# A change to a kernel

A Trainium2 kernel in Tile. Each change is traced through the code before it is run; then its result is given, and at the end why.

## The inputs

From the reference program:

~~~python
D_MODEL = 1024
BATCH = 1
SEQ = 1024
DEPTH = 1
CHUNK = 64
MIX_WIDTH = D_MODEL
M_WIDTH = MIX_WIDTH // 2
M_HEADS = 4
M_HD = M_WIDTH // M_HEADS
M_CONV = 4
R_WIDTH = MIX_WIDTH - M_WIDTH
R_HD = 64
R_HEADS = R_WIDTH // R_HD
R_DECAY_LR = 64
R_A_LR = 64
R_G_LR = 128
M_SIZES = (M_WIDTH, M_WIDTH, M_WIDTH, M_WIDTH, M_HEADS, M_HEADS)
R_SIZES = (R_WIDTH, R_WIDTH, R_WIDTH, R_DECAY_LR, R_A_LR, R_G_LR)
M_COLS = sum(M_SIZES)
R_COLS = sum(R_SIZES)
IN_COLS = M_COLS + R_COLS
X_HEADS = 4
X_HD = D_MODEL // X_HEADS
N_MEM = 256
N_EXPERTS = 32
TOP_K = 4
D_FF = D_MODEL
SWIGLU_LIMIT = 7.0
SWIGLU_ALPHA = 1.702
MOE_BLOCK = 128
LN_EPS = 1e-5
HEAD_NORM_EPS = 1e-5
RWKV_GN_EPS = 64e-5
DN_ALPHA = (2 * DEPTH) ** 0.25
DN_BETA = (8 * DEPTH) ** -0.25
kernel_name = 'hybrid_mlstm_rwkv7_moe_encoder'
~~~

The reference program's inputs, by name, type and shape:

~~~text
x: float32 [1, 1024, 1024]
mem: float32 [1, 256, 1024]
ln0_g: float32 [1024]
ln0_b: float32 [1024]
w_in: float32 [1, 1024, 3848]
m_conv_w: float32 [1, 4, 1024]
m_conv_b: float32 [1, 1024]
m_ig_b: float32 [1, 4]
m_fg_b: float32 [1, 4]
m_norm_g: float32 [1, 512]
r_mu: float32 [1, 1792]
r_w0: float32 [1, 512]
r_w2: float32 [1, 64, 512]
r_a0: float32 [1, 512]
r_a2: float32 [1, 64, 512]
r_g2: float32 [1, 128, 512]
r_kk: float32 [1, 512]
r_ka: float32 [1, 512]
r_rk: float32 [1, 512]
r_gn_g: float32 [1, 512]
r_gn_b: float32 [1, 512]
w_out: float32 [1, 1024, 1024]
ln1_g: float32 [1, 1024]
ln1_b: float32 [1, 1024]
x_wq: float32 [1, 1024, 1024]
x_wkv: float32 [1, 1024, 2048]
x_wo: float32 [1, 1024, 1024]
ln2_g: float32 [1, 1024]
ln2_b: float32 [1, 1024]
moe_wr: float32 [1, 1024, 32]
moe_br: float32 [1, 32]
moe_w1: float32 [1, 32, 1024, 2048]
moe_b1: float32 [1, 32, 2048]
moe_w2: float32 [1, 32, 1024, 1024]
moe_b2: float32 [1, 32, 1024]
ln3_g: float32 [1, 1024]
ln3_b: float32 [1, 1024]
~~~

## The kernel

This version passes the check below. Parts that the changes do not touch are left out, as marked.

~~~python
import math
from contextlib import contextmanager
import concourse.bass as bass
import concourse.tile as tile
from concourse import mybir
from concourse.masks import make_identity
F32 = mybir.dt.float32
F32R = mybir.dt.float32r
BF16 = mybir.dt.bfloat16
I32 = mybir.dt.int32
AF = mybir.ActivationFunctionType
ALU = mybir.AluOpType
AX = mybir.AxisListType
PSUM = bass.MemoryType.PSUM
DRAM = bass.MemoryType.DRAM
P = 128
S = 1024
D = 1024
NT = S // P
KT = D // P
DN_ALPHA = 2.0 ** 0.25
# ... lines 22 to 30 left out
def make_ctx(nc, tc, const, psum):
    K = Ctx()
    K.nc, K.tc, K.const = nc, tc, const
    K.ident = const.tile([P, P], F32, name="ident")
    make_identity(nc, K.ident)
    K.eps = const.tile([P, 4], F32, name="eps")
# ... lines 37 to 41 left out
class Order:
# ... lines 43 to 58 left out
    def when(self, condition):
        last = dict(self._last)
# ... lines 61 to 65 left out
    def either(self, condition, then, other):
        last = dict(self._last)
# ... lines 68 to 92 left out
    def add(self, rank, gen, delay=0.0):
# ... lines 94 to 123 left out
class Model:
# ... lines 125 to 129 left out
    def add(self, rank, gen, delay=0.0):
# ... lines 131 to 163 left out
        self.last = max(self.last, t)
    def start(self, t):
        return t[2] if t[4] is None else max(t[2], self.rings[t[4]][0])
    def run(self):
        self.order.watch = self
        while self.tasks:
# ... lines 170 to 194 left out
            else:
                wait = self.last + HOP if self.last > self.now else self.now + r[1]
# ... lines 197 to 206 left out
    K.nc.scalar.copy(out=hi, in_=src)
    K.nc.vector.tensor_tensor(out=lo, in0=src, in1=hi, op=ALU.subtract)
# ... lines 209 to 211 left out
    for row, name, n in ((R_MU, "r_mu", 14), (R_CB, "m_conv_b", 8), (R_MG, "m_norm_g", 4),
                         (R_W0, "r_w0", 4), (R_A0, "r_a0", 4), (R_KK, "r_kk", 4),
                         (R_KA, "r_ka", 4), (R_RK, "r_rk", 4), (R_GG, "r_gn_g", 4),
                         (R_GB, "r_gn_b", 4)):
# ... lines 216 to 218 left out
    ps = psum.tile([P, 512], F32, name="cc_ps", tag="tp")
    nc.tensor.transpose(out=ps[:, :N_ROWS], in_=raw, identity=K.ident[:N_ROWS, :N_ROWS])
    K.cc = K.const.tile([P, N_ROWS], F32, name="cc")
    nc.vector.tensor_copy(K.cc, ps[:, :N_ROWS])
    K.omu = K.const.tile([P, 14], F32, name="omu")
    nc.vector.tensor_scalar(out=K.omu, in0=K.cc[:, R_MU:R_MU + 14], scalar1=-1.0, scalar2=1.0,
                            op0=ALU.mult, op1=ALU.add)
    K.oka = K.const.tile([P, 4], F32, name="oka")
# ... lines 227 to 230 left out
    K.nc.sync.dma_start(out=t, in_=ap.rearrange("(o n) -> o n", o=1).broadcast_to([P, n]))
# ... lines 232 to 242 left out
def layer_norm(K, pool, out, xin, g, b, eps_col=0):
# ... lines 244 to 249 left out
    rs = pool.tile([P, 2], F32, name="ln_rs", tag="ln_rs", bufs=4)
# ... lines 251 to 256 left out
def transpose_split(K, psum, src, hT, lT, col):
    nc = K.nc
    for q in range(2):
        ps = psum.tile([P, 512], F32, name="tp", tag="tp", bufs=2)
        for j in range(4):
            k = q * 4 + j
            nc.tensor.transpose(out=ps[:, j * P:(j + 1) * P], in_=src[:, k * P:(k + 1) * P],
                                identity=K.ident)
# ... lines 265 to 267 left out
    nc.tensor.matmul(out, ah, bh, start=start, stop=False)
    nc.tensor.matmul(out, ah, bl, start=False, stop=False)
    nc.tensor.matmul(out, al, bh, start=False, stop=stop)
def rstd_steps(T, out, var, eps, eps_col):
    K, nc = T.K, T.nc
# ... lines 273 to 280 left out
def norm_rows(T, x, st=None):
# ... lines 282 to 289 left out
    rs = T.tile([P, 2], "ln_rs", 3)
# ... lines 291 to 302 left out
    def __init__(self, K, pool, w, c0, raws=3, bufs=3):
# ... lines 304 to 308 left out
        nc.scalar.copy(out=self.h, in_=raw)
        nc.vector.tensor_tensor(out=self.l, in0=raw, in1=self.h, op=ALU.subtract)
def proj_cm(K, ps, W, xh, xl, n=512, ks=range(KT)):
# ... lines 312 to 320 left out
def phase_ln0(K, A, h_d, hTh, hTl, pool, psum):
    plain, xs = K.nc, []
    K.nc = nc = Order(K.tc, plain, ("tensor", "scalar", "vector", "gpsimd"))
    nc.scalar.preload_act_table_set("natural_log_exp_and_others")
    for i in range(NT):
        xs.append(pool.tile([P, D], F32, name="xt", tag="xt", bufs=NT))
# ... lines 327 to 330 left out
    def tile_of(i):
# ... lines 332 to 337 left out
        rs = pool.tile([P, 3], F32, name="ln_rs", tag="ln_rs", bufs=NT)
# ... lines 339 to 358 left out
            ps = psum.tile([P, 512], F32, name="tp", tag="tp", bufs=2)
# ... lines 360 to 369 left out
    K.nc = plain
# ... lines 371 to 378 left out
    K.headones = const.tile([P, P], F32, name="headones")
# ... lines 380 to 382 left out
    K.fc = const.tile([P, 4, NT], F32, name="fc")
    K.mask3 = const.tile([P, 3, P], F32, name="mask3")
# ... lines 385 to 388 left out
    K.maskb = const.tile([P, 4, P], BF16, name="maskb")
# ... lines 390 to 392 left out
    K.identb = const.tile([P, P], BF16, name="identb")
    nc.vector.tensor_copy(K.identb, K.ident)
    K.bsel = const.tile([4, 4, P], F32, name="bsel")
# ... lines 396 to 398 left out
    K.ones4 = const.tile([4, P], F32, name="ones4")
    nc.gpsimd.memset(K.ones4, 1.0)
    K.bselb = const.tile([96, 4, P], BF16, name="bselb")
# ... lines 402 to 404 left out
    K.onesb = const.tile([96, P], BF16, name="onesb")
    nc.gpsimd.memset(K.onesb, 1.0)
    K.gub = const.tile([96, S], BF16, name="gub")
    K.gwb = const.tile([96, S], BF16, name="gwb")
class Mixer:
    def __init__(self, K, A, O, hTh, hTl, wpool, psum):
        self.K, self.A, self.O = K, A, O
        self.hTh, self.hTl, self.wpool, self.psum = hTh, hTl, wpool, psum
        self.w_in = A["w_in"][0]
    def tmp(self, rows=P):
# ... lines 415 to 417 left out
        ps = self.psum.tile([P, S], F32, name="pj", tag="pj")
# ... lines 419 to 425 left out
        K, A, nc, pool = self.K, self.A, self.K.nc, self.pool
# ... lines 427 to 437 left out
    def rwkv_pair(self, p):
        K, O, nc, pool, psum, tmp, proj = self.K, self.O, self.K.nc, self.pool, self.psum, self.tmp, self.proj
# ... lines 440 to 445 left out
        gT = tmp()
        for h2 in range(2):
# ... lines 448 to 461 left out
        for h2 in range(2):
# ... lines 463 to 514 left out
        for h2 in range(2):
            hs = slice(h2 * 512, (h2 + 1) * 512)
            bp = psum.tile([P, 512], F32, name="ax", tag="ax")
# ... lines 518 to 532 left out
    def gates(self):
        K, A, nc, pool, psum, tmp = self.K, self.A, self.K.nc, self.pool, self.psum, self.tmp
# ... lines 535 to 543 left out
        ps = psum.tile([P, S], F32, name="pj", tag="pj")
# ... lines 545 to 581 left out
        K.ge = K.const.tile([P, NT, 3, 4], F32, name="ge")
        for h in range(2):
            ps = psum.tile([P, 4, 96], F32, name="gps", tag="ax")
            for c in range(4):
                nc.tensor.transpose(out=ps[:, c, :], in_=G[:, (h * 4 + c) * P:(h * 4 + c + 1) * P],
                                    identity=K.ident[:96, :96])
# ... lines 588 to 595 left out
        ps = psum.tile([P, 32], F32, name="aps", tag="ax")
        nc.tensor.matmul(ps, K.ones4, abd.rearrange("p a b -> p (a b)"), start=True, stop=True)
        K.ga = K.const.tile([P, 4, NT], F32, name="ga")
        nc.vector.tensor_copy(K.ga, ps.rearrange("p (a b) -> p a b", a=4))
    def mlstm_heads(self):
        K, O, nc, pool = self.K, self.O, self.K.nc, self.pool
# ... lines 602 to 613 left out
        K, O, nc, tmp = self.K, self.O, self.K.nc, self.tmp
# ... lines 615 to 639 left out
        K, O, nc = self.K, self.O, self.K.nc
# ... lines 641 to 664 left out
    def inverse_pair(self, p, td, pool):
# ... lines 666 to 669 left out
        TT = pool.tile([P, NU, P], F32, name="TT", tag="TT", bufs=2)
# ... lines 671 to 693 left out
        nc.scalar.copy(out=Wt[32:64], in_=wps[32:64])
        nc.scalar.copy(out=Wt[96:128], in_=wps[96:128])
# ... lines 696 to 702 left out
        nc.scalar.mul(out=TT[0:32, :, 32:64], in_=xps[0:32], mul=-1.0)
        nc.scalar.mul(out=TT[64:96, :, 96:128], in_=xps[64:96], mul=-1.0)
        nc.scalar.mul(out=Tc64[32:64, :, 0:32], in_=xps[32:64], mul=-1.0)
# ... lines 706 to 724 left out
    def run(self, dr):
        K, tc = self.K, self.K.tc
        with tc.tile_pool(reuse_waits="tile", name="projr", bufs=1) as self.pool:
# ... lines 728 to 737 left out
        with tc.tile_pool(reuse_waits="tile", name="projm", bufs=1) as self.pool, tc.tile_pool(reuse_waits="tile", name="inv", bufs=1) as inv:
# ... lines 739 to 745 left out
        K.nc = plain
# ... lines 747 to 750 left out
class Chunks:
    def __init__(self, K, A, O, h_d, h1_d):
        self.K, self.A, self.O, self.h_d, self.h1_d = K, A, O, h_d, h1_d
    def run(self):
        K, A, tc = self.K, self.A, self.K.tc
        plain = K.nc
        with tc.tile_pool(reuse_waits="tile", name="che", bufs=1, side="right") as self.early, tc.tile_pool(reuse_waits="tile", name="ch", bufs=1) as pool, tc.tile_pool(reuse_waits="tile", name="chp", bufs=1, space=PSUM) as psum:
# ... lines 758 to 777 left out
        K.nc = plain
    def tile(self, shape, name, bufs, dt=F32):
        return (self.early if name in EARLY else self.pool).tile(shape, dt, name=name, tag=name, bufs=bufs)
    def bank(self, tag, bufs, shape=(P, 512)):
        return self.psum.tile(list(shape), F32, name=tag, tag=tag, bufs=bufs)
# ... lines 783 to 786 left out
    def load_r(self, c):
        B = self.r[c] = Ctx()
# ... lines 789 to 796 left out
    def load_m(self, c):
        B = self.m[c] = Ctx()
# ... lines 799 to 801 left out
        K, nc = self.K, self.nc
# ... lines 803 to 818 left out
        K, nc = self.K, self.nc
# ... lines 820 to 855 left out
    def chain(self):
        K, nc = self.K, self.nc
        heads = [(p, i, slice((2 * p + i) * 64, (2 * p + i + 1) * 64)) for p in range(4) for i in range(2)]
        self.load_t(0)
        for c in range(NT):
            yield lambda: self.prepared >= c
            B, first, Z, ar, TT = self.r[c], c == 0, self.Z, self.ar[c], self.TT[c]
# ... lines 863 to 882 left out
            yp = from_state(1)
# ... lines 884 to 896 left out
            if c < NT - 1:
# ... lines 898 to 904 left out
                if not first:
# ... lines 906 to 908 left out
            y2 = self.bank("rc", 2)
# ... lines 910 to 921 left out
    def rwkv_out(self, c, y):
        K, nc = self.K, self.nc
# ... lines 924 to 927 left out
        nc.vector.tensor_tensor(out=y, in0=y, in1=st[:, 0].unsqueeze(2).broadcast_to([P, 8, 64]), op=ALU.subtract)
# ... lines 929 to 935 left out
        nc.vector.tensor_tensor(out=y, in0=y, in1=st[:, 2].unsqueeze(2).broadcast_to([P, 8, 64]), op=ALU.mult)
        yield 0.0, 1.0
        yield "tp"
        tp = self.bank("tp", 1, (P, 4, P))
        yf = y.rearrange("p a b -> p (a b)")
        for p in range(4):
            nc.tensor.transpose(out=tp[:, p], in_=yf[:, p * P:(p + 1) * P], identity=K.ident)
        mx = self.tile([P, 4, P], "mxr", 1)
        for p in range(4):
            nc.scalar.activation(out=mx[:, p], in_=tp[:, p], func=AF.Identity, scale=K.cc[:, R_GG + p:R_GG + p + 1],
                                 bias=K.cc[:, R_GB + p:R_GB + p + 1])
# ... lines 947 to 954 left out
    def mlstm(self):
        K, nc, ge = self.K, self.nc, self.K.ge
        for c in range(NT):
            yield lambda: self.chained >= c - 2
            B, first, tcs = self.m[c], c == 0, slice(c * P, (c + 1) * P)
            yield "tp"
            va = self.tile([P, 4, 129], "va", 1)
            tp = self.bank("tp", 1, (P, 4, P))
            for h in range(4):
                nc.tensor.transpose(out=tp[:, h], in_=B.v[:, h], identity=K.ident)
            nc.gpsimd.memset(va[:, :, 128:129], 1.0)
            nc.scalar.copy(out=va[:, :, 0:128], in_=tp)
            wb = self.tile([96, 4, P], "wb", 1, BF16)
            nc.gpsimd.tensor_tensor(out=wb, in0=K.bselb, in1=K.gwb[:, tcs].unsqueeze(1).broadcast_to([96, 4, P]),
                                    op=ALU.mult)
            if c < NT - 1:
                wv = self.tile([P, 4, 129], "wv", 1)
                nc.gpsimd.tensor_tensor(out=wv, in0=va, in1=ge[:, c, 2, :].unsqueeze(2).broadcast_to([P, 4, 129]),
# ... lines 973 to 976 left out
            tp = self.bank("tp", 1, (P, 4, P))
            for h in range(4):
                nc.tensor.transpose(out=tp[:, h], in_=B.k[:, h], identity=K.ident)
            nc.scalar.copy(out=kt, in_=tp)
            yield 0.5, 0.0, 1.0
            yield "m"
            ep = self.bank("m", 2)
            flat = lambda t: t.rearrange("p a b -> p (a b)")
            nc.tensor.matmul(ep, K.gub[:, tcs], flat(K.bselb), start=True, stop=False)
            nc.tensor.matmul(ep, K.onesb, flat(wb), start=False, stop=False)
            nc.tensor.matmul(ep, K.identb, flat(K.maskb), start=False, stop=True)
# ... lines 988 to 991 left out
            sp = self.bank("m", 2)
# ... lines 993 to 999 left out
            for g in range(2):
                gs = slice(2 * g, 2 * g + 2)
                if not first:
                    yield "m"
                    o2 = self.bank("m", 2, (P, 2, 129))
# ... lines 1005 to 1011 left out
                o1 = self.bank("m", 2, (P, 2, 129))
# ... lines 1013 to 1015 left out
                if first:
                    nc.scalar.copy(out=num[:, gs], in_=o1)
# ... lines 1018 to 1020 left out
            if c < NT - 1:
                self.load_m(c + 1)
                for g in range(2):
                    yield "m"
                    dp = self.bank("m", 2, (P, 2, 129))
# ... lines 1026 to 1028 left out
                    if first:
# ... lines 1030 to 1037 left out
    def mlstm_out(self, c, num):
        K, nc = self.K, self.nc
# ... lines 1040 to 1051 left out
        rs = self.tile([P, 3, 4], "mrs", 2)
        nc.vector.tensor_tensor(out=rs[:, 2], in0=mv[:, :, 1], in1=r, op=ALU.mult)
        nc.vector.tensor_tensor(out=rs[:, 2], in0=rs[:, 2], in1=r, op=ALU.mult)
        yield 0.0, 2.0
        yield from rstd_steps(self, rs[:, 0], rs[:, 2], 1e-5, 0)
        nc.vector.tensor_tensor(out=rs[:, 0], in0=rs[:, 0], in1=r, op=ALU.mult)
        nc.vector.scalar_tensor_tensor(out=rs[:, 1], in0=mv[:, :, 0], scalar=-1.0, in1=rs[:, 0], op0=ALU.mult,
# ... lines 1059 to 1061 left out
        for h in range(4):
            nc.scalar.activation(out=hs[:, h], in_=num[:, h, 0:128], func=AF.Identity, scale=rs[:, 0, h:h + 1],
                                 bias=rs[:, 1, h:h + 1])
        yield 0.0, 1.0
        yield "tp"
        tp = self.bank("tp", 1, (P, 4, P))
        for h in range(4):
            nc.tensor.transpose(out=tp[:, h], in_=hs[:, h], identity=K.ident)
# ... lines 1070 to 1075 left out
    def project(self):
        K, nc, W = self.K, self.nc, self.W
        for c in range(NT):
            yield lambda: self.weighted and min(self.rwkv_done, self.mlstm_done) >= c and self.normed >= c - 2
            mh, ml = self.mix[c]
            rt = self.tile([P, D], "resid", 2)
            nc.sync.dma_start(out=rt, in_=self.h_d[c * P:(c + 1) * P, :])
            yield 0.0, 1.0
            for n in range(2):
                ns = slice(n * 512, (n + 1) * 512)
                op = self.bank("op", 1)
                for k in range(KT):
                    nc.tensor.matmul(op, mh[:, k], W[0][:, k, ns], start=(k == 0), stop=False)
                    nc.tensor.matmul(op, mh[:, k], W[1][:, k, ns], start=False, stop=False)
                    nc.tensor.matmul(op, ml[:, k], W[0][:, k, ns], start=False, stop=(k == KT - 1))
                    yield 0.65, 0.0
                nc.vector.scalar_tensor_tensor(out=rt[:, ns], in0=rt[:, ns], scalar=DN_ALPHA, in1=op, op0=ALU.mult,
# ... lines 1093 to 1097 left out
        K, nc = self.K, self.nc
# ... lines 1099 to 1101 left out
class Attention:
    def __init__(self, K, A, R, O, h1_d):
        self.K, self.A, self.R, self.O, self.h1_d = K, A, R, O, h1_d
    def run(self):
        K, tc, plain = self.K, self.K.tc, self.K.nc
        K.nc = self.nc = Order(tc, plain, ATTN_ORDERED)
# ... lines 1108 to 1110 left out
        with pool("wk") as wk:
            self.psum, kvt, self.pool = prep.__enter__(), kvT.__enter__(), kv.__enter__()
            self.kv = [kvt.tile([P, 2 * KT, 256], F32R, name=f"kv{i}") for i in range(2)]
            self.WK = [wk.tile([P, KT, D], F32R, name=f"WK{i}") for i in range(2)]
# ... lines 1115 to 1121 left out
            with pool("vw") as vw:
                self.VW = [vw.tile([P, KT, D], F32R, name=f"VW{i}") for i in range(2)]
# ... lines 1124 to 1130 left out
                self.keep = pool("keepr", side="right")
                self.R.setup(self.keep.__enter__())
                with pool("at") as self.pool, pool("atp", space=PSUM) as self.psum:
                    self.tiles()
        K.nc = plain
    def tile(self, shape, name, bufs, dt=F32):
        return self.pool.tile(shape, dt, name=name, tag=name, bufs=bufs)
    def bank(self, tag, bufs, shape=(P, 512)):
        return self.psum.tile(list(shape), F32, name=tag, tag=tag, bufs=bufs)
    def memory(self):
        K, nc, pool = self.K, self.nc, self.pool
        mem = []
        for i in range(2):
            mem.append(self.tile([P, KT, P], "w_raw", 3).rearrange("p k n -> p (k n)"))
# ... lines 1145 to 1147 left out
        for i in range(2):
            for q in range(2):
                yield "tp"
                ps = self.bank("tp", 3)
                for j in range(4):
                    k = q * 4 + j
                    nc.tensor.transpose(out=ps[:, j * P:(j + 1) * P], in_=mem[i][:, k * P:(k + 1) * P],
                                        identity=K.ident)
                cs = slice(i * P, i * P + P)
# ... lines 1157 to 1159 left out
        for c in range(2 * KT):
            if c + 1 < 2 * KT:
                W.append(Wcols(K, pool, self.A["x_wkv"][0], (c + 1) * P, 3, 2))
            yield "pr"
            ps = self.bank("pr", 4)[:, :256]
# ... lines 1165 to 1168 left out
    def query_weights(self, pool):
        K, nc = self.K, self.nc
        wq = self.A["x_wq"][0].rearrange("(k p) n -> p k n", p=P)
        raw = []
        def load(h):
            raw.append(pool.tile([P, KT, 256], F32, name="wq", tag="wq", bufs=2))
            nc.sync.dma_start(out=raw[h], in_=wq[:, :, h * 256:(h + 1) * 256])
        load(0)
        for h in range(4):
# ... lines 1178 to 1180 left out
            T = [pool.tile([P, 2, D], F32R, name=n, tag=n, bufs=2) for n in ("wqh", "wql")]
            for d in range(2):
                for q in range(2):
                    yield "tp"
                    ps = self.bank("tp", 3)
                    for j in range(4):
                        nc.tensor.transpose(out=ps[:, j * P:(j + 1) * P],
                                            in_=raw[h][:, q * 4 + j, d * P:(d + 1) * P], identity=K.ident)
                    qs = slice(q * 512, q * 512 + 512)
                    split(K, T[0][:, d, qs], T[1][:, d, qs], ps)
                    yield 0.5, 0.0, 1.5
            self.wqT[h] = T
            self.nT = h + 1
    def score_weights(self):
        K, nc = self.K, self.nc
        for h in range(4):
            yield lambda: self.nT > h and self.nk >= 2 * h + 2
            T = self.wqT[h]
            for c2 in range(4):
                yield "pr"
                ps = self.bank("pr", 4, (P, 2, 256))
                for j in range(2):
                    cs = slice((2 * c2 + j) * P, (2 * c2 + j + 1) * P)
                    for d in range(2):
                        kh, kl = self.kv[0][:, 2 * h + d], self.kv[1][:, 2 * h + d]
                        nc.tensor.matmul(ps[:, j], T[0][:, d, cs], kh, start=d == 0, stop=False)
                        nc.tensor.matmul(ps[:, j], T[0][:, d, cs], kl, start=False, stop=False)
                        nc.tensor.matmul(ps[:, j], T[1][:, d, cs], kh, start=False, stop=d == 1)
                hs = slice(h * 256, (h + 1) * 256)
# ... lines 1210 to 1212 left out
    def output_weights(self):
        K, nc = self.K, self.nc
        raws = []
        for r in range(KT):
            raw = self.tile([P, KT, P], "w_raw", 3).rearrange("p k n -> p (k n)")
            nc.sync.dma_start(out=raw, in_=self.A["x_wo"][0][r * P:(r + 1) * P, :])
            raws.append(raw)
# ... lines 1220 to 1230 left out
    def value_weights(self):
        K, nc = self.K, self.nc
        for h in range(4):
            ps = [self.bank("pr", 4) for i in range(4)]
            for d in range(2):
                yield lambda: self.nO >= 2 * h + d + 1
                wh, wl = self.wo[2 * h + d]
                for m in range(2):
                    vh, vl = (t[:, KT + 2 * h + d, m * P:(m + 1) * P] for t in self.kv)
                    for n in range(2):
                        ns = slice(n * 512, (n + 1) * 512)
                        o = ps[2 * m + n]
                        nc.tensor.matmul(o, vh, wh[:, ns], start=d == 0, stop=False)
                        nc.tensor.matmul(o, vh, wl[:, ns], start=False, stop=False)
                        nc.tensor.matmul(o, vl, wh[:, ns], start=False, stop=d == 1)
                        if d == 1:
                            split(K, self.VW[0][:, 2 * h + m, ns], self.VW[1][:, 2 * h + m, ns], o)
                        yield 0.65, 0.0
                self.nV = 2 * h + d + 1
    def tiles(self):
        K, A = self.K, self.A
        self.g = bcast_rows(K, self.pool, A["ln2_g"][0], D, "ln2g")
# ... lines 1253 to 1258 stand in the diff
        self.w.add(3, self.project())
        self.w.add(0, self.R.biases(self, A), 12.0)
        self.w.run()
    def load_tiles(self):
        for i in range(2):
            yield from self.load_h(i)
    def load_h(self, i):
        K, nc = self.K, self.nc
        hh, hl = self.h[i] = [self.tile([P, KT, P], n, 2, F32R) for n in ("hh", "hl")]
        for q in range(2):
            qs = slice(q * 4, q * 4 + 4)
# ... lines 1270 to 1274 left out
            tp = self.bank("tp", 2, (P, 4, P))
            for j in range(4):
                nc.tensor.transpose(out=tp[:, j], in_=raw[:, j], identity=K.ident)
# ... lines 1278 to 1280 left out
    def scores(self):
        K, nc, WK = self.K, self.nc, self.WK
        for i in range(NT):
            yield lambda: self.loaded >= i and self.projected >= i - 2
            hh, hl = self.h[i]
            sp = self.bank("sp", 1, (P, D))
            for n in range(2):
                ns = slice(n * 512, (n + 1) * 512)
                for k in range(KT):
                    nc.tensor.matmul(sp[:, ns], hh[:, k], WK[0][:, k, ns], start=(k == 0), stop=False)
                    nc.tensor.matmul(sp[:, ns], hh[:, k], WK[1][:, k, ns], start=False, stop=False)
                    nc.tensor.matmul(sp[:, ns], hl[:, k], WK[0][:, k, ns], start=False, stop=(k == KT - 1))
# ... lines 1293 to 1303 left out
            for h in range(4):
                nc.scalar.activation(out=pr[:, h], in_=s4[:, h], func=AF.Exp, scale=SCORE_SCALE,
                                     bias=st[:, 0, h:h + 1], accum_out=st[:, 1, h:h + 1])
            self.w.add(0, self.softmax(i, pr, st), 1.7)
            yield 0.0, 1.7
    def softmax(self, i, pr, st):
        K, nc = self.K, self.nc
# ... lines 1311 to 1317 left out
        for q in range(2):
            yield "tp"
            tp = self.bank("tp", 2, (P, 4, P))
            for n in range(4):
                c = q * 4 + n
                nc.tensor.transpose(out=tp[:, n], in_=pf[:, c * P:(c + 1) * P], identity=K.ident)
# ... lines 1324 to 1327 left out
    def project(self):
        K, nc, W = self.K, self.nc, self.VW
        for i in range(NT):
            yield lambda: self.scored >= i and self.done >= i - 2
            th, tl = self.p[i]
            rt, st = self.tile([P, D], "h2", 2), None
            nc.sync.dma_start(out=rt, in_=self.h1_d[i * P:(i + 1) * P, :])
            yield 0.0, 1.0
            for n in range(2):
                ns = slice(n * 512, (n + 1) * 512)
                op = self.bank("pr", 2)
                for k in range(KT):
                    nc.tensor.matmul(op, th[:, k], W[0][:, k, ns], start=(k == 0), stop=False)
                    nc.tensor.matmul(op, th[:, k], W[1][:, k, ns], start=False, stop=False)
                    nc.tensor.matmul(op, tl[:, k], W[0][:, k, ns], start=False, stop=(k == KT - 1))
                    yield 0.65, 0.0
                nc.vector.scalar_tensor_tensor(out=rt[:, ns], in0=rt[:, ns], scalar=DN_ALPHA, in1=op, op0=ALU.mult,
                                               op1=ALU.add)
                if i == NT - 1:
                    if n == 0:
                        st = self.tile([P, 2, 6], "ln_st", 3)
                    nc.vector.bn_stats(out=st[:, n, :], in_=rt[:, ns])
# ... lines 1350 to 1357 left out
NE = 32
NDUMP = 128
LIMIT = 7.0
SW_ALPHA = 1.702
class Router:
    def __init__(self, K, A, keep, h2_d, acc_d):
        nc = K.nc
        self.K, self.h2_d, self.acc_d = K, h2_d, acc_d
        self.wr = keep.tile([P, KT, NE], F32, name="wr")
        nc.sync.dma_start(out=self.wr, in_=A["moe_wr"][0].rearrange("(k p) e -> p k e", p=P))
        self.br = bcast_rows(K, keep, A["moe_br"][0], NE, "br")
        z = keep.tile([P, P], F32, name="zrow")
        nc.gpsimd.memset(z, 0.0)
        for t in (h2_d, acc_d):
            nc.sync.dma_start(out=t[S:S + NDUMP, :].rearrange("r (a n) -> r a n", a=KT),
                              in_=z.unsqueeze(1).broadcast_to([P, KT, P]))
    def setup(self, keep):
        K, nc = self.K, self.K.nc
        self.cols = keep.tile([P, NT, NE, 6], BF16, name="cols")
        iof = keep.tile([P, 2 * P], F32, name="iof")
        flat = iof.rearrange("p (a b) -> p a b", a=NT)
        nc.gpsimd.iota(flat, pattern=[[1, NT], [0, NE]], base=0, channel_multiplier=0,
                       allow_small_or_imprecise_dtypes=True)
        nc.gpsimd.tensor_copy(self.cols[:, :, :, 0], flat)
        nc.gpsimd.iota(flat, pattern=[[0, NT], [0, NE]], base=0, channel_multiplier=1,
                       allow_small_or_imprecise_dtypes=True)
        nc.gpsimd.tensor_copy(self.cols[:, :, :, 1], flat)
        nc.gpsimd.memset(self.cols[:, :, :, 2], 1.0)
        self.iota = keep.tile([P, 2 * P], BF16, name="iota")
# ... lines 1387 to 1389 left out
        self.iota4 = keep.tile([P, 4, 32], F32, name="iota4")
        nc.gpsimd.iota(self.iota4, pattern=[[0, 4], [1, 32]], base=0, channel_multiplier=0,
                       allow_small_or_imprecise_dtypes=True)
        self.tri = keep.tile([P, P], BF16, name="tri")
# ... lines 1394 to 1396 left out
        self.ones = keep.tile([P, P], BF16, name="ones")
        nc.gpsimd.memset(self.ones, 1.0)
        self.row1 = keep.tile([P, NE], F32, name="row1")
        nc.gpsimd.memset(self.row1, 1.0)
        self.dump = keep.tile([P, 1], F32, name="dump")
        nc.gpsimd.iota(self.dump, pattern=[[0, 1]], base=-S, channel_multiplier=-1,
                       allow_small_or_imprecise_dtypes=True)
        self.dump4 = keep.tile([P, 1], F32, name="dump4")
        self.quarter = keep.tile([P, 1], F32, name="quarter")
        for g in range(4):
            rs = slice(32 * g, 32 * g + 32)
            nc.gpsimd.iota(self.dump4[rs], pattern=[[0, 1]], base=-S, channel_multiplier=-1,
                           allow_small_or_imprecise_dtypes=True)
            nc.gpsimd.memset(self.quarter[rs], float(g))
        self.selb = keep.tile([P, NT, NE], BF16, name="selb")
        self.pos = keep.tile([P, NT, NE], F32, name="pos")
        self.posb = keep.tile([P, NT, NE], BF16, name="posb")
# ... lines 1414 to 1427 stand in the diff
                for r in range(3):
                    nc.sync.dma_start(out=raw[32 * r:32 * r + 32, :], in_=A[name][0][:, cs])
                yield 0.0, 3.0
                for r in range(3):
                    rs = slice(32 * r, 32 * r + 32)
                    nc.scalar.copy(out=part, in_=raw)
                    yield 0.0, 0.8
                    nc.vector.tensor_copy(t[rs, cs], part[rs])
# ... lines 1436 to 1438 left out
    def emit(self, T, i, h2):
        K, nc = self.K, T.nc
        rows = slice(i * P, (i + 1) * P)
        queue = nc.gpsimd if i >= NT - 2 else nc.scalar
        queue.dma_start(out=self.h2_d[rows, :], in_=h2)
        hT = T.tile([P, KT, P], "h2T", 1) if i < NT - 1 else T.tile([P, 4, 256], "prob", 1).rearrange(
            "p h (a t) -> p (h a) t", a=2)
        for q in range(2):
            yield "tp"
            tp = T.bank("tp", 2, (P, 4, P))
            for n in range(4):
                c = q * 4 + n
                nc.tensor.transpose(out=tp[:, n], in_=h2[:, c * P:(c + 1) * P], identity=K.ident)
            nc.scalar.copy(out=hT[:, q * 4:q * 4 + 4], in_=tp)
            yield 0.5, 0.0, 1.0
        yield 0.0, 0.8
        yield "lg"
        lp = T.bank("lg", 2)
        for k in range(KT):
            nc.tensor.matmul(lp[:, :NE], hT[:, k], self.wr[:, k], start=(k == 0), stop=(k == KT - 1))
        small = lambda n, w=NE: T.tile([P, w], n, 2)
        b = lambda t: t.broadcast_to([P, NE])
        lg = small("lg")
        nc.vector.tensor_tensor(out=lg, in0=lp[:, :NE], in1=self.br, op=ALU.add)
        top = small("top", 8)
        nc.vector.max(out=top, in_=lg)
        v1, v4 = top[:, 0:1], top[:, 3:4]
        gt, eq, ce, ex = small("gt"), small("eq"), small("ce"), small("ex")
        nc.vector.tensor_tensor(out=gt, in0=lg, in1=b(v4), op=ALU.is_gt)
        nc.vector.tensor_tensor(out=eq, in0=lg, in1=b(v4), op=ALU.is_equal)
        need = small("need", 2)
        nc.vector.tensor_reduce(out=need[:, 0:1], in_=gt, axis=AX.X, op=ALU.add)
        nc.vector.tensor_scalar(out=need[:, 0:1], in0=need[:, 0:1], scalar1=-1.0, scalar2=4.0, op0=ALU.mult,
                                op1=ALU.add)
        nc.vector.tensor_tensor_scan(out=ce, data0=self.row1, data1=eq, initial=0.0, op0=ALU.mult, op1=ALU.add)
        nc.vector.tensor_tensor(out=ce, in0=ce, in1=b(need[:, 0:1]), op=ALU.is_le)
        nc.vector.tensor_tensor(out=eq, in0=eq, in1=ce, op=ALU.mult)
        sel = small("sel")
        nc.vector.tensor_tensor(out=sel, in0=gt, in1=eq, op=ALU.add)
        nc.vector.tensor_copy(self.selb[:, i], sel)
# ... lines 1479 to 1487 stand in the diff
            nc.tensor.matmul(pp[:, :NE], self.ones, self.selb[:, j], start=(j == 0), stop=False)
        nc.tensor.matmul(pp[:, :NE], self.tri, self.selb[:, i], start=(i == 0), stop=True)
        if i == NT - 1:
            for j in range(NT):
                nc.tensor.matmul(pp[:, NE:2 * NE], self.ones, self.selb[:, j], start=(j == 0), stop=(j == NT - 1))
        nc.vector.scalar_tensor_tensor(out=self.pos[:, i], in0=pp[:, :NE], scalar=1.0, in1=sel, op0=ALU.add,
                                       op1=ALU.mult)
        nc.vector.tensor_scalar(out=self.pos[:, i], in0=self.pos[:, i], scalar1=-1.0, scalar2=None, op0=ALU.add)
        nc.vector.tensor_scalar(out=self.posb[:, i], in0=self.pos[:, i], scalar1=256.0, scalar2=None, op0=ALU.min)
        nc.vector.tensor_tensor(out=ex, in0=ex, in1=sel, op=ALU.mult)
# ... lines 1498 to 1503 stand in the diff
            nc.vector.tensor_copy(self.cols[:, i, :, j], ex)
        if i == NT - 1:
            nu = small("nu")
            nc.vector.tensor_scalar(out=nu, in0=pp[:, NE:2 * NE], scalar1=-128.0, scalar2=0.0, op0=ALU.add, op1=ALU.max)
            nc.vector.tensor_scalar(out=nu, in0=nu, scalar1=1.0 / 32, scalar2=31.0 / 64, op0=ALU.mult, op1=ALU.add)
            nc.vector.tensor_copy(self.units, nu)
# ... lines 1510 to 1515 stand in the diff
    def count(self, e, oh, lp):
        for i in range(NT):
            self.K.nc.tensor.matmul(lp, oh[:, i], self.cols[:, i, e], start=(i == 0), stop=(i == NT - 1))
    def slots(self, lp, dump, pool, nb):
        nc = self.K.nc
        ls = pool.tile([P, nb, 8], F32, name="ls", tag=f"ls{nb}", bufs=2)
        nc.vector.tensor_copy(ls[:, :, :6], lp[:, :6 * nb].rearrange("p (b c) -> p b c", b=nb))
# ... lines 1523 to 1541 left out
AHEAD = 4
# ... lines 1543 to 1546 left out
def phase_moe(K, A, R, h2_d, acc_d, out_d, n_exp=NE):
    nc, tc = K.nc, K.tc
    plain = nc
    K.nc = nc = order = Order(tc, nc, ORDERED)
    w1, w2 = A["moe_w1"][0], A["moe_w2"][0]
    acc4 = acc_d.rearrange("r (g n) -> (r g) n", g=4)
    with tc.tile_pool(reuse_waits="tile", name="moe", bufs=1) as pool, tc.tile_pool(reuse_waits="tile", name="moep", bufs=1, space=PSUM) as psum:
# ... lines 1554 to 1556 left out
        pos = [0]
# ... lines 1558 to 1570 left out
        def split_next():
            if pos[0] >= len(stream):
                return
            item = stream[pos[0]]
            wh = pool.tile([P, 2, 512], F32R, name="wh", tag="wh", bufs=AHEAD + 1)
            wl = pool.tile([P, 2, 512], F32R, name="wl", tag="wl", bufs=AHEAD + 1)
            nc.scalar.copy(out=wh, in_=raw[item])
            eng = nc.gpsimd if pos[0] % 24 in ON_POOL else nc.vector
# ... lines 1579 to 1588 stand in the diff
                nc.tensor.matmul(ps[:, n], st_h, wl[:, n], start=False, stop=last)
            split_next()
        def bias(ps, b, e, cols):
            for n in range(2):
                nc.tensor.matmul(ps[:, n], K.sel[:, e:e + 1].broadcast_to([96, P]), b[:, cols(n):cols(n) + 512],
                                 start=True, stop=False)
        def prep_oh(e, b):
            oh = pool.tile([P, NT, P], BF16, name="oh", tag="oneh", bufs=1)
# ... lines 1597 to 1602 left out
        def prep(e):
# ... lines 1604 to 1606 left out
            xg = pool.tile([P, D], F32, name="xg", tag="xg", bufs=1)
# ... lines 1608 to 1618 left out
        def prep_units(e):
            idx = xs[e][0]
            xg2 = pool.tile([P, D], F32, name="xg2", tag="xg2", bufs=1)
# ... lines 1622 to 1627 left out
        def prep_t(e, q):
            _, _, xg, _, xh, xl = xs[e]
            tp = psum.tile([P, 4, P], F32, name="tp", tag="tp", bufs=2)
            for n in range(4):
                c = q * 4 + n
                nc.tensor.transpose(out=tp[:, n], in_=xg[:, c * P:(c + 1) * P], identity=K.ident)
            split(K, xh[:, 4 * q:4 * q + 4], xl[:, 4 * q:4 * q + 4], tp)
        def unit_w1(e, j, hu, xT, w):
            m, n = xT.shape[2], hu.shape[2]
            b1 = K.b1.rearrange("p (a j g n) -> p a j g n", a=2, j=2, n=n)
            se = K.sel[:, e:e + 1].broadcast_to([96, m])
            for g in range(P // m):
                nc.tensor.matmul(hu[m * g:m * g + m], se, b1[:, :, j, g], start=True, stop=False,
                                 tile_position=(0, m * g))
            for k in range(KT):
                wk = w((j, k))
                for g in range(P // m):
                    nc.tensor.matmul(hu[m * g:m * g + m], xT[:, k], wk[:, :, g * n:(g + 1) * n], start=False,
                                     stop=(k == KT - 1), tile_position=(0, m * g))
        def unit_w2(e, act, m, w):
            nb, n = m // 32, 8 * m
            tp = psum.tile([P, 4, P], F32, name="tpu2", tag="tp", bufs=2)
            for j in range(2):
                for b in range(nb):
                    nc.tensor.transpose(out=tp[:, j * nb + b], in_=act[j][:, b * P:(b + 1) * P], identity=K.ident)
# ... lines 1653 to 1669 stand in the diff
                step(0, 64)
                with nc.when(nus[e] > 2):
                    nc.either(nus[e] > 3, lambda: step(64, 64), lambda: step(64, 32))
            nc.either(nus[e] > 1, pairs, lambda: step(0, 32))
        def units_w1(e, j, st):
            if j == 0:
                st["xuT"] = pool.tile([P, KT, P], F32, name="xuT", tag="xuT", bufs=1)
                for q in range(2):
                    tp = psum.tile([P, 4, P], F32, name="tpx", tag="tp", bufs=2)
                    for n in range(4):
                        k = q * 4 + n
                        nc.tensor.transpose(out=tp[:, n], in_=xs[e][3][:, k * P:(k + 1) * P], identity=K.ident)
                    nc.scalar.copy(out=st["xuT"][:, 4 * q:4 * q + 4], in_=tp)
# ... lines 1683 to 1689 left out
        def units_w2(e, st):
            def step(t, m):
                yp = unit_w2(e, [st[j][:, 4 * t:4 * t + 4 * m] for j in range(2)], m, lambda key: raw[e, key])
                n = 8 * m
                for g in range(P // m):
                    nc.vector.tensor_copy(out=y2[t:t + m, g * n:(g + 1) * n], in_=yp[m * g:m * g + m, :n])
            by_units(e, step)
        def units_rest(e, n):
            cur = {}
            def again(key):
                if key not in cur:
                    cur.clear()
                    cur[key] = load(e, key, "al")
                return cur[key]
            pm = pool.tile([P, NT], F32, name="pm", tag="pm", bufs=1)
            nc.vector.tensor_scalar(out=pm, in0=R.pos[:, :, e], scalar1=-128.0 - 32.0 * NSTAT, scalar2=None,
                                    op0=ALU.add)
            with tc.For_i(NSTAT, n, 1):
                oh = pool.tile([P, NT, P], BF16, name="oh1", tag="ah", bufs=1)
# ... lines 1709 to 1718 left out
                xu = pool.tile([P, D], F32, name="xu", tag="ysb", bufs=1)
# ... lines 1720 to 1722 left out
                for k in range(KT):
                    nc.tensor.transpose(out=tp[:, k], in_=xu[:32, k * P:(k + 1) * P], identity=K.ident[:32, :32])
                xuT = pool.tile([P, KT, 32], F32, name="xuT1", tag="xuT", bufs=1)
                nc.scalar.copy(out=xuT, in_=tp)
                act = []
                for j in range(2):
                    hu = psum.tile([P, 2, P], F32, name="hur", tag="hu", bufs=2)
                    unit_w1(e, j, hu, xuT, again)
                    act.append(pool.tile([P, 512], F32, name="gcr", tag="gcu", bufs=2)[:, :P])
                    glu(K, pool, hu, act[j], "u")
                yp = unit_w2(e, act, 32, again)
                yu = pool.tile([P, 256], F32, name="yus", tag="yus", bufs=1)
                nc.scalar.activation(out=yu, in_=yp[:, :256], func=AF.Copy, scale=rg[:, 1])
# ... lines 1736 to 1738 left out
        def scatter(y, row):
            nc.gpsimd.indirect_dma_start(out=acc_d[:, :], out_offset=bass.IndirectOffsetOnAxis(ap=row, axis=0),
# ... lines 1741 to 1747 left out
        y2 = pool.tile([P, D], F32, name="y2", tag="y2", bufs=1)
# ... lines 1749 to 1761 left out
        for e in range(n_exp):
# ... lines 1763 to 1765 left out
            ah = pool.tile([P, KT, P], F32R, name="ah", tag="ah", bufs=1)
            al = pool.tile([P, KT, P], F32R, name="al", tag="al", bufs=1)
            def act_t(j, act):
                tp = psum.tile([P, 4, P], F32, name="tp", tag="tp", bufs=2)
                for n in range(4):
                    nc.tensor.transpose(out=tp[:, n], in_=act[:, n * P:(n + 1) * P], identity=K.ident)
                split(K, ah[:, 4 * j:4 * j + 4], al[:, 4 * j:4 * j + 4], tp)
            hu = psum.tile([P, 2, 512], F32, name="hu", tag="hu", bufs=2)
            bias(hu, K.b1, e, lambda n: n * D)
            for k in range(KT):
# ... lines 1776 to 1784 left out
                product(hu, xh[:, k], xl[:, k], (e, (0, k)), k == KT - 1)
# ... lines 1786 to 1788 left out
            bias(hu, K.b1, e, lambda n: n * D + 512)
            for k in range(KT):
# ... lines 1791 to 1795 left out
                if k == LS and late:
                    late_static(*late)
                if k == KA1:
                    with nc.when(nus[e] > 0):
                        units_w1(e, 0, st)
                    if more:
                        loads(e + 1, KEYS[:8])
                product(hu, xh[:, k], xl[:, k], (e, (1, k)), k == KT - 1)
# ... lines 1804 to 1810 stand in the diff
                if k == KA2:
                    with nc.when(nus[e] > 0):
                        units_w1(e, 1, st)
                    if more:
                        loads(e + 1, KEYS[8:16])
                if k == PU and more:
# ... lines 1817 to 1823 stand in the diff
                units_w2(e, st)
            late = (e, y, idx, rg)
            if more:
                loads(e + 1, KEYS[16:])
            for key in KEYS:
                raw.pop((e, key))
        final = Final(K, A, pool, lambda n: pool.tile([P, 2, 512], F32, name="W", tag=f"W{n}",
                                                      bufs=1).rearrange("p a n -> p (a n)"), acc_d, out_d)
# ... lines 1832 to 1834 left out
        K.nc = nc = plain
# ... lines 1836 to 1841 left out
class Final:
    def __init__(self, K, A, pool, take, acc_d, out_d):
        self.K, self.acc_d, self.out_d, self.pool, self.take = K, acc_d, out_d, pool, take
        self.g, self.b = take(0), take(1)
        for t, n in ((self.g, "ln3_g"), (self.b, "ln3_b")):
            K.nc.sync.dma_start(out=t, in_=A[n][0].rearrange("(o n) -> o n", o=1).broadcast_to([P, D]))
    def run(self):
        K, plain = self.K, self.K.nc
# ... lines 1850 to 1852 left out
        for i in range(NT):
            xs.append(self.take(2 + i))
            nc.sync.dma_start(out=xs[i], in_=self.acc_d[i * P:(i + 1) * P, :])
            st.append(small[:, i * 32:i * 32 + 32])
        for i in range(NT + 1):
# ... lines 1858 to 1868 left out
            if i < NT:
# ... lines 1870 to 1876 left out
                nc.scalar.activation(out=r, in_=var, func=AF.Sqrt, bias=K.eps[:, 0:1])
# ... lines 1878 to 1891 left out
def hybrid_encoder(tc, A, out):
    nc = tc.nc
    with tc.tile_pool(reuse_waits="tile", name="const", bufs=1) as const, tc.tile_pool(name="dr", bufs=1, space=DRAM) as dr:
        K = make_ctx(nc, tc, const, None)
# ... lines 1896 to 1901 left out
        h_d = dr.tile([S, D], F32, name="d_h")
        h1_d = dr.tile([S, D], F32, name="d_h1")
        h2_d = dr.tile([S + NDUMP, D], F32, name="d_h2")
        acc_d = dr.tile([S + NDUMP, D], F32, name="d_acc")
        with tc.tile_pool(reuse_waits="tile", name="mixc", bufs=1) as mixc:
            K.const = mixc
            mixer_consts(K)
            with tc.tile_pool(reuse_waits="tile", name="hT", bufs=1) as hp, tc.tile_pool(reuse_waits="tile", name="wp", bufs=1) as wpool, \
                    tc.tile_pool(reuse_waits="tile", name="psA", bufs=2, space=PSUM) as psum:
                hTh = [hp.tile([P, KT, 512], F32R, name=f"hTh{i}") for i in range(2)]
                hTl = [hp.tile([P, KT, 512], F32R, name=f"hTl{i}") for i in range(2)]
                with tc.tile_pool(reuse_waits="tile", name="ln0", bufs=1) as pool:
# ... lines 1914 to 1918 left out
        with tc.tile_pool(reuse_waits="tile", name="keep", bufs=1) as keep:
            R = Router(K, A, keep, h2_d, acc_d)
            attention = Attention(K, A, R, O, h1_d)
            attention.run()
            phase_moe(K, A, R, h2_d, acc_d, out)
            attention.keep.__exit__(None, None, None)
_INS = ["x", "mem", "ln0_g", "ln0_b", "w_in", "m_conv_w", "m_conv_b", "m_ig_b", "m_fg_b", "m_norm_g",
        "r_mu", "r_w0", "r_w2", "r_a0", "r_a2", "r_g2", "r_kk", "r_ka", "r_rk", "r_gn_g", "r_gn_b", "w_out",
        "ln1_g", "ln1_b", "x_wq", "x_wkv", "x_wo", "ln2_g", "ln2_b", "moe_wr", "moe_br", "moe_w1", "moe_b1",
        "moe_w2", "moe_b2", "ln3_g", "ln3_b"]
def kernel(**inputs):
# ... lines 1930 to 1933 left out
    arrays, A = {}, {}
# ... lines 1935 to 1937 left out
        A[name] = nc.dram_tensor(f"in_{name}_dram", a.shape, mybir.dt.from_np(a.dtype), kind="ExternalInput").ap()
    out = nc.dram_tensor("out_0_dram", (1, S, D), F32, kind="ExternalOutput").ap()
# ... lines 1940 to 1943 left out
~~~

## The check

Each version is built for the chip and then run in the instruction-level simulator with its race detector on. The run must end, and the outputs must be finite and agree with the reference within bounds. A version can fail by a data race, a semaphore race, a deadlock, NaN or inf, wrong values, a read of memory that it has not written, or a refusal by the build. The simulator fills memory that was never written with NaN and refuses most reads of bytes that still belong to an earlier tile. Tile gives a tile its slot at its first write; tiles of one tag take their slots in the order in which the code first writes them, while other ready work may be reordered; a deadlock over slots is found when the kernel is built. The race detector takes semaphore waits and drains, with what follows from them, as order. Queue order serves between TensorE's matmuls and transposes, except in the row-tile case below; on another engine it does not order a compute instruction's write after an earlier compute instruction's read, whatever the distance. It also counts as data races, when nothing orders them, two engines on one PSUM bank and 32-partition quadrant, reads included; two matmuls from different row tiles of one tiling mode into one bank and quadrant; and two Pool instructions in which different Q7 cores both read or both write the same 16 partitions, the cores being counted from each operand's start partition. A wait on an engine's compute instruction covers its earlier compute instructions. Most reads of SBUF or PSUM bytes last written under another tensor's name are refused, padding included.

## Change 1, to the kernel above

~~~diff
--- before.py
+++ after.py
@@ -1253,6 +1253,9 @@
         self.b = bcast_rows(K, self.pool, A["ln2_b"][0], D, "ln2b")
         self.loaded = self.scored = self.projected = self.done = -1
         self.p, self.x, self.h = {}, {}, {}
+        self.b2 = self.tile([P, 256], "b2q", 1)
+        for r in range(4):
+            self.nc.sync.dma_start(out=self.b2[32 * r:32 * r + 32, :], in_=A["moe_b2"][0][:, 256 * r:256 * r + 256])
         self.w = Model(self.nc, {"tp": 2, "lg": 2})
         self.w.add(0, self.load_tiles())
         self.w.add(2, self.scores())
@@ -1414,14 +1417,13 @@
         self.units = keep.tile([P, NE], I32, name="units")
         self.most = keep.tile([P, 1], I32, name="most")
         K.b1 = keep.tile([96, 2 * D], BF16, name="b1p")
-        K.b2 = keep.tile([96, D], BF16, name="b2p")
         K.sel = keep.tile([96, NE], BF16, name="sel")
     def biases(self, T, A):
         K, nc = self.K, T.nc
         for r in range(3):
             rs = slice(32 * r, 32 * r + 32)
             nc.vector.tensor_copy(K.sel[rs, :], K.ident[rs, rs])
-        for t, name, n in ((K.b1, "moe_b1", 2 * D), (K.b2, "moe_b2", D)):
+        for t, name, n in ((K.b1, "moe_b1", 2 * D),):
             for c in range(0, n, 512):
                 cs = slice(c, c + 512)
                 raw, part = T.tile([96, 512], "braw", 1), T.tile([96, 512], "bpart", 1, BF16)
@@ -1479,9 +1481,6 @@
         nc.vector.tensor_tensor(out=ex, in0=lg, in1=b(v1), op=ALU.subtract)
         nc.scalar.activation(out=ex, in_=ex, func=AF.Exp)
         yield 1.7, 1.9, 1.0
-        ac = T.tile([P, KT, P], "h2T", 1).rearrange("p k n -> p (k n)")
-        nc.scalar.mul(out=ac, in_=h2, mul=DN_ALPHA)
-        queue.dma_start(out=self.acc_d[rows, :], in_=ac)
         yield "lg"
         pp = T.bank("lg", 2)
         for j in range(i):
@@ -1498,6 +1497,8 @@
         nc.vector.tensor_reduce(out=need[:, 1:2], in_=ex, axis=AX.X, op=ALU.add)
         nc.vector.reciprocal(out=need[:, 1:2], in_=need[:, 1:2])
         nc.vector.tensor_tensor(out=ex, in0=ex, in1=b(need[:, 1:2]), op=ALU.mult)
+        g4 = T.tile([P, 4, NE], "g4", 1)
+        nc.gpsimd.tensor_copy(g4, ex.unsqueeze(1).broadcast_to([P, 4, NE]))
         nc.vector.tensor_copy(self.cols[:, i, :, 3], ex)
         for j in (4, 5):
             nc.vector.tensor_tensor(out=ex, in0=ex, in1=self.cols[:, i, :, j - 1], op=ALU.subtract)
@@ -1510,6 +1511,24 @@
             nc.vector.tensor_reduce(out=need[:, 0:1], in_=nu, axis=AX.X, op=ALU.max)
             nc.vector.tensor_copy(self.most, need[:, 0:1])
         yield 0.3, 2.5, 0.5
+        yield "lg"
+        tp = T.bank("lg", 2)
+        nc.tensor.transpose(out=tp[:, :P], in_=g4.rearrange("p a e -> p (a e)"), identity=K.ident)
+        gT = T.tile([P, P], "gT", 1)
+        nc.scalar.copy(out=gT, in_=tp[:, :P])
+        yield 0.0, 0.5
+        ac = T.tile([P, KT, P], "h2T", 1).rearrange("p k n -> p (k n)")
+        for n in range(2):
+            yield "lg"
+            bp = T.bank("lg", 2)
+            for r in (2 * n, 2 * n + 1):
+                rs = slice(32 * r, 32 * r + 32)
+                nc.tensor.matmul(bp[:, 256 * (r % 2):256 * (r % 2) + 256], gT[rs], T.b2[rs], start=True, stop=True)
+            ns = slice(n * 512, n * 512 + 512)
+            nc.vector.scalar_tensor_tensor(out=ac[:, ns], in0=h2[:, ns], scalar=DN_ALPHA, in1=bp, op0=ALU.mult,
+                                           op1=ALU.add)
+            yield 0.0, 0.0
+        queue.dma_start(out=self.acc_d[rows, :], in_=ac)
     def one_hot(self, oh, pos, iota):
         self.K.nc.vector.tensor_tensor(out=oh, in0=iota.unsqueeze(1).broadcast_to([P, NT, P]),
                                        in1=pos.unsqueeze(2).broadcast_to([P, NT, P]), op=ALU.is_equal)
@@ -1579,10 +1598,10 @@
             eng.tensor_tensor(out=wl, in0=raw[item], in1=wh, op=ALU.subtract)
             sp[item] = (wh, wl)
             pos[0] += 1
-        def product(ps, st_h, st_l, item, last=False):
+        def product(ps, st_h, st_l, item, last=False, first=False):
             wh, wl = sp.pop(item)
             for n in range(2):
-                nc.tensor.matmul(ps[:, n], st_l, wh[:, n], start=False, stop=False)
+                nc.tensor.matmul(ps[:, n], st_l, wh[:, n], start=first, stop=False)
             for n in range(2):
                 nc.tensor.matmul(ps[:, n], st_h, wh[:, n], start=False, stop=False)
             for n in range(2):
@@ -1653,17 +1672,13 @@
             aT = pool.tile([P, 4, P], F32, name="aTu", tag="aTu", bufs=1)
             nc.scalar.copy(out=aT[:, :2 * nb], in_=tp[:, :2 * nb])
             yp = psum.tile([P, 512], F32, name="yu", tag="tp", bufs=2)
-            se = K.sel[:, e:e + 1].broadcast_to([96, m])
-            for g in range(P // m):
-                nc.tensor.matmul(yp[m * g:m * g + m, :n], se, K.b2[:, g * n:(g + 1) * n], start=True,
-                                 stop=False, tile_position=(0, m * g))
             for k in range(KT):
                 j, g0, b = k // 4, k % 4 // nb, k % nb
                 st = aT[:, j * nb + b, g0 * m:g0 * m + m]
                 for g in range(P // m):
                     nc.tensor.matmul(yp[m * g:m * g + m, :n], st,
                                      w(k).rearrange("p a n -> p (a n)")[:, g * n:(g + 1) * n],
-                                     start=False, stop=(k == KT - 1), tile_position=(0, m * g))
+                                     start=(k == 0), stop=(k == KT - 1), tile_position=(0, m * g))
             return yp
         def by_units(e, step):
             def pairs():
@@ -1804,7 +1819,6 @@
             act = pool.tile([P, 512], F32, name="act", tag="gcs", bufs=1)
             glu(K, pool, hu, act, "s")
             yp = psum.tile([P, 2, 512], F32, name="y", tag="y", bufs=1)
-            bias(yp, K.b2, e, lambda n: n * 512)
             for k in range(KT):
                 if k == A1:
                     act_t(1, act)
@@ -1817,7 +1831,7 @@
                     prep_units(e + 1)
                 if k in PT and more:
                     prep_t(e + 1, PT.index(k))
-                product(yp, ah[:, k], al[:, k], (e, k), k == KT - 1)
+                product(yp, ah[:, k], al[:, k], (e, k), k == KT - 1, k == 0)
             y = pool.tile([P, D], F32, name="ysb", tag="ysb", bufs=1)
             nc.scalar.activation(out=y, in_=yp.rearrange("p a n -> p (a n)"), func=AF.Copy, scale=rg[:, 1, 0:1])
             with nc.when(nus[e] > 0):
~~~

### Trace

1. Hunks in diff order.
 - `tiles`: new `self.b2`, tag `b2q`, [128, 256] F32, filled by four DMAs of 32 partitions each.
 - `setup`: `K.b2`, [96, 1024] BF16, leaves `keep`.
 - `biases`: the loop keeps `K.b1` only.
 - `emit`, first removal: the early `ac` (tag `h2T`), its `nc.scalar.mul` and its store go.
 - `emit`, `g4`: a Pool copy of `ex`, [128, 4, 32].
 - `emit`, tail: a transpose into an `lg` bank, `gT`, four matmuls into two `lg` banks `bp`, the combine on VectorE, the store to `acc_d`.
 - `product`: new argument `first`, which sets `start`.
 - `unit_w2`: the bias matmuls go; `start=(k == 0)`.
 - `phase_moe`: `bias(yp, K.b2, ...)` goes, and `product(yp, ...)` passes `k == 0`.

2. `self.b2`. For r = 0, partitions 0..31 take columns 0..255 of the 32 expert rows; for r = 3, partitions 96..127 take columns 768..1023. Each source is [32, 256], the same as its destination, and all 128 partitions get written. `emit` reads it as `T.b2`. Is T the object that owns it? `tiles` sets it on the Attention object, and `biases` is called as `self.R.biases(self, A)` with that object as T. The call of `emit` is left out, but `emit` uses `T.bank`, `T.tile` and `T.nc`, which Attention provides. The DMA writes precede the reads under the same name, so Tile orders them.

3. Space. `keep` loses 2 KiB per partition. The `at` pool gains 1 KiB (`b2q`), 512 bytes (`g4`) and 512 bytes (`gT`). The growth is small and no total can be formed from the printed lines.

4. Remaining users of `K.b2`: the prints show the two in `unit_w2` and in the static path, and both go. `K.sel` and `K.b1` remain, and `bias` still serves `hu`.

5. The gate copy. `nc.gpsimd.tensor_copy(g4, ex.unsqueeze(1).broadcast_to([P, 4, NE]))` reads SBUF and writes SBUF, legal for Pool. The next VectorE instructions subtract from `ex` in place. Does that overwrite race with the Pool read? It is a write after a read across engines on one tile, for which Tile puts a wait. At this point `ex` holds the normalised gates, before the subtractions for columns 4 and 5, so the value is the wanted one.

6. The transpose. `g4` flattened is [128 tokens, 128], column 32a + e. The output `tp[:, :P]` has partition 32a + e and token along the free dimension. It is F32 in and out with the F32 identity. `gT` copies it through ScalarE, which may read PSUM. So `gT[32r:32r+32]` is [32 experts, 128 tokens] for every r: four copies, one per partition block.

7. The bias matmuls, by hand. First trip n = 0: `bp = T.bank("lg", 2)`, [128, 512] F32, that is 2048 bytes per partition, exactly one bank.
 - r = 0: `gT[0:32]`, `T.b2[0:32]` into `bp[:, 0:256]`.
 - r = 1: `gT[32:64]`, `T.b2[32:64]` into `bp[:, 256:512]`.

 Second trip n = 1: r = 2 takes partitions 64..95 into columns 0..255 of the next bank, r = 3 takes partitions 96..127 into columns 256..511.

 The values come out right if each runs alone: the second `start=True` clears the written-bits of the bank, not the data, and nothing accumulates afterwards.

8. Which array rows do these use? No `tile_position` is given. The Trainium skill's TensorE page says the row tile follows from where lhsT and rhs start in SBUF, at 0/32/64/96, and that small-K matmuls at different 32-row starts run concurrently, with starts about 4 ns apart. So r = 0 sits in row tile 0 and r = 1 in row tile 32, in one tiling mode (K = 32, M = 128). Both outputs span all 128 partitions, hence all four quadrants of the one bank.

9. Is anything between them that orders them? The two matmuls stand next to each other in the inner `for r` loop, with no yield and no other instruction. Their inputs `gT` and `T.b2` are ready for both. Their output columns are disjoint. Tile leaves two TensorE instructions to queue order, and the check says queue order does not serve across row tiles. The Trainium skill's PSUM page says different row tiles cannot access the same bank at the same time, that software must synchronise them, and that such writes into one bank and quadrant raised the collision error when measured. Disjoint columns do not help, since the unit is bank by quadrant. The pair r = 0 / r = 1 therefore conflicts, and r = 2 / r = 3 does in the second bank, for every i from 0 to 7.

10. The combine. `scalar_tensor_tensor` has one PSUM input, `bp`, and one SBUF tensor, `h2`; that is legal. `ac[:, 0:512]` and then `ac[:, 512:1024]` are filled before the store. `h2` lives longer than before, in a tag with two buffers, which Tile's releases cover.

11. Slots of tag `h2T` (one buffer). `ac` is first written in trip n = 0 and finished in n = 1, with yields between. Could `emit(i+1)` put its `hT` copy between the two, so that its matmuls stand in front of the second `bp` matmuls on TensorE while `hT` waits for `ac`? That depends on whether two emits may interleave, and the callers and the body of Model are left out. It stays a possibility only. Bank tag `lg` with two buffers rotates pp, tp, bp, bp, each read soon after by ScalarE or VectorE.

12. `product` with `first`. At k = 0 the st_l matmuls for n = 0 and n = 1 start two separate banks ([P, 2, 512] F32), and the later ones accumulate. Calls for `hu` leave `first` False after `bias`. This closes.

13. `unit_w2` with `start=(k == 0)`. For m = 32, the groups g = 0..3 write partitions 32g..32g+31, one quadrant each, so each start clears only its own quadrant. For m = 64 there are two groups of two quadrants. All use row position 0 and different column tiles, which may share a bank. The sum is complete over k = 0..7.

14. Arithmetic of the move: `acc_d` starts at alpha·h2 plus the sum of gate times b2, and the experts add gate times the product without the bias. This matches the former sum, and the dump rows do not matter.

15. Weighing. The row-tile conflict in `bp` is present on every schedule from the first routed tile; the slot cycle of step 11 is only possible and would need unseen lines. The forecast is a data race, in PSUM, between the matmuls on `gT[0:32]` and `gT[32:64]` into one bank.

Verdict before the run: it fails with a data race (chance of passing: 6 in 100).

### Result

The version failed with a data race.

~~~text
PsumBankConflict: PSUM bank conflict (core 0): PE WRITE(lg_8030) and the earlier PE WRITE(lg_8030) both use PSUM bank 7, partitions 0-31, and nothing orders them: the earlier instruction is PE instruction #4426 and engine PE is only synchronized with PE instructions through #4419. PSUM collision: two Tensor Engine matmuls from different row tiles (stationary operands at SBUF partitions 0 and 32, tiling mode 32x128) write the same PSUM bank quadrant (partitions 0-127 and 0-127) without ordering. The PE array runs different row tiles of one tiling mode concurrently; on trn2 this is NRT error 1004 (PSUM_COLLISION) at 4 or more fp32 columns per matmul and silently wrong sums at 1-2 columns.
Prior Instruction I-8031 :  PE Matmult wait:S[Activation_49]>=598 out=[dt.float32@lg_8030_set:[[512, 128], [1, 256]]] in=[dt.float32@b2q_7496_set:[[256, 32], [1, 256]], dt.float32@gT_8019_set:[[128, 32], [1, 128]]] start_tensor_calc=True stop_tensor_calc=True tile_size=(32, 128) tile_position=(0, 0) 
Current Instruction I-8032 :  PE Matmult out=[dt.float32@lg_8030_set+256:[[512, 128], [1, 256]]] in=[dt.float32@b2q_7496_set+8192:[[256, 32], [1, 256]], dt.float32@gT_8019_set+4096:[[128, 32], [1, 128]]] start_tensor_calc=True stop_tensor_calc=True tile_size=(32, 128) tile_position=(32, 0)  update:S[PE_49]+=8
~~~

## Trying a fix

Step 9 found this fault. Instructions I-8031 and I-8032 are the r = 0 and r = 1 matmuls of the new `emit` tail, with stationary operands at partitions 0 and 32. Both write `lg_8030`, bank 7. A repair must give each row tile its own bank, with a combine in between before reuse.

~~~diff
--- before.py
+++ after.py
@@ -1519,14 +1519,12 @@
         yield 0.0, 0.5
         ac = T.tile([P, KT, P], "h2T", 1).rearrange("p k n -> p (k n)")
-        for n in range(2):
-            yield "lg"
+        yield "lg"
+        for r in range(4):
             bp = T.bank("lg", 2)
-            for r in (2 * n, 2 * n + 1):
-                rs = slice(32 * r, 32 * r + 32)
-                nc.tensor.matmul(bp[:, 256 * (r % 2):256 * (r % 2) + 256], gT[rs], T.b2[rs], start=True, stop=True)
-            ns = slice(n * 512, n * 512 + 512)
-            nc.vector.scalar_tensor_tensor(out=ac[:, ns], in0=h2[:, ns], scalar=DN_ALPHA, in1=bp, op0=ALU.mult,
-                                           op1=ALU.add)
-            yield 0.0, 0.0
+            rs = slice(32 * r, 32 * r + 32)
+            nc.tensor.matmul(bp[:, :256], gT[rs], T.b2[rs], start=True, stop=True)
+            ns = slice(256 * r, 256 * r + 256)
+            nc.vector.scalar_tensor_tensor(out=ac[:, ns], in0=h2[:, ns], scalar=DN_ALPHA, in1=bp[:, :256],
+                                           op0=ALU.mult, op1=ALU.add)
         queue.dma_start(out=self.acc_d[rows, :], in_=ac)
     def one_hot(self, oh, pos, iota):
~~~

Each `bp` has one matmul. Slots alternate, and r = 2 waits for the combine of r = 0, which waited for its matmul, so no bank sees two unordered row tiles. The space is unchanged. With no yield between the writes of `ac` and its store, no other `emit` can enter there. The risks are the single-buffer `g4` and `gT` held across yields, longer-lived `h2`, and unseen Model lines that count `lg` banks. The remaining order looks sound. Chance of passing: 83 in 100.

The patched version passed the check.

The run confirms that one bank per matmul, with a combine before each reuse, clears the conflict, r = 2 and r = 3 included; the patched version was not run on a chip. The patch cures the fault. "A repair must give each row tile its own bank" is too strong: a wait between two matmuls sharing a bank would also serve. It gives up the paired writes and the yields between combines; four narrower combines replace two.

## Why change 1 failed

The deciding rule is in the check, the message and the Trainium skill's PSUM page: different row tiles may not write one bank and quadrant at once, and software must order them.

Before the change these lines were safe. `emit` made `ac` with `nc.scalar.mul` alone, and the matmuls on `K.b2` started at partition 0, in one row position.

A chip is harmed too: the PSUM page and the message give error 1004 at 4 or more fp32 columns per matmul, and here there are 256. No chip run of this kernel is shown.

The trace in hindsight. Steps 8 and 9 decided it, and they hold. The message confirms the first pair; the twin at r = 2 and r = 3 follows from the same lines but is not named.

Step 10's "in a tag with two buffers" rests partly on left-out lines: `project` prints the tag `h2` with two buffers, but the call that passes a tile to `emit` is not printed. Step 11's slot cycle on `h2T` also hung on unseen callers, and the result settles it: a deadlock over slots is found when the kernel is built, and this version reached the simulator. Its list of `lg` tiles is one short: `lp` takes a bank of that tag before `pp` in each `emit`, so the rotation is lp, pp, tp, bp, bp. The patched version writes all four quarters of `ac` and issues its store with no yield between them, so that opening is gone there.

To carry over. When a change splits a small-K matmul over stationary operands at different 32-partition starts, check that no two row tiles write the same PSUM bank and quadrant unordered. Disjoint columns and TensorE queue order do not separate them; a bank per row tile does, and so does a wait between the two writes.
